# A change to a kernel

A Trainium2 kernel in Tile. Each change is traced through the code before it is run; then its result is given, and at the end why.

## The inputs

From the reference program:

~~~python
D_MODEL = 1024
BATCH = 1
SEQ = 1024
DEPTH = 2
CTX_LEN = 256
GRID_W = 64
Q_BLOCK = 128
ROPE_BASE = 10000.0
EPS = 1e-6
GQA_HEADS = 8
GQA_KV_HEADS = 2
GQA_HEAD_DIM = 64
MLA_HEADS = 8
MLA_Q_RANK = 256
MLA_KV_RANK = 128
MLA_NOPE_DIM = 64
MLA_ROPE_DIM = 32
MLA_V_DIM = 64
ATTN_WIDTH = GQA_HEADS * GQA_HEAD_DIM + MLA_HEADS * MLA_V_DIM
ATTN_SPLITS = (GQA_HEADS * GQA_HEAD_DIM, GQA_KV_HEADS * GQA_HEAD_DIM, GQA_KV_HEADS * GQA_HEAD_DIM,
               MLA_Q_RANK, MLA_KV_RANK, MLA_ROPE_DIM, ATTN_WIDTH)
ATTN_IN = (GQA_HEADS + 2 * GQA_KV_HEADS) * GQA_HEAD_DIM + MLA_Q_RANK + MLA_KV_RANK + MLA_ROPE_DIM + ATTN_WIDTH
HY_WIDTH = D_MODEL
HY_ORDER = 2
HY_SHORT = 3
HY_BANDS = 16
HY_EMB = 1 + 2 * HY_BANDS
HY_FFN = 64
HY_FAST_DECAY = 0.3
HY_SLOW_DECAY = 1.5
HY_DECAY_TARGET = 1e-2
kernel_name = "hybrid_gqa_mla_hyena_prefix_dit"
~~~

The reference program's inputs, by name, type and shape:

~~~text
x: float32 [1, 1024, 1024]
c: float32 [1, 1024]
ctx: float32 [1, 256, 1024]
c_ctx: float32 [1024]
ada_w: float32 [2, 1024, 3072]
ada_b: float32 [2, 3072]
norm_w: float32 [2, 1024]
attn_w_in: float32 [1, 1024, 2208]
attn_q_norm: float32 [1, 64]
attn_k_norm: float32 [1, 64]
mla_q_norm: float32 [1, 256]
mla_kv_norm: float32 [1, 128]
mla_w_uq: float32 [1, 256, 768]
mla_w_ukv: float32 [1, 128, 1024]
attn_w_out: float32 [1, 1024, 1024]
hy_w_in: float32 [1, 1024, 4096]
hy_conv_w: float32 [1, 3, 3072]
hy_conv_b: float32 [1, 3072]
hy_ffn_w1: float32 [1, 33, 64]
hy_ffn_b1: float32 [1, 64]
hy_ffn_w2: float32 [1, 64, 64]
hy_ffn_b2: float32 [1, 64]
hy_ffn_w3: float32 [1, 64, 4096]
hy_ffn_b3: float32 [1, 4096]
hy_freq: float32 [1, 64]
hy_skip: float32 [1, 2, 1024]
hy_w_out: float32 [1, 1024, 1024]
final_norm_w: float32 [1024]
~~~

## The kernel

This version passes the check below. Parts that the changes do not touch are left out, as marked.

~~~python
from collections import deque
from contextlib import ExitStack
import numpy as np
import concourse.bass as bass
import concourse.tile as tile
from concourse import mybir
F32 = mybir.dt.float32
F32R = mybir.dt.float32r
AF = mybir.ActivationFunctionType
ALU = mybir.AluOpType
AX = mybir.AxisListType
PSUM = bass.MemoryType.PSUM
DRAM = bass.MemoryType.DRAM
P = 128
D = 1024
T = 1024
NT = 8
NC = 2
NK = 8
KEYS = 1280
EPS = 1e-6
SC_A = 64.0 ** -0.5
SC_M = 96.0 ** -0.5
PI_IN = 3.1415925
C1 = 6.28125
C2 = 0.0019350051879882812
# ... lines 27 to 32 stand in the diff
    def __init__(self):
        self.now = 0.0
# ... lines 35 to 41 stand in the diff
            r = next(s[2])
        except StopIteration:
            self.live.remove(s)
            return
        if callable(r):
            s[4] = r
            s[3] = self.now
# ... lines 49 to 54 stand in the diff
                if s[4] is not None and s[4]():
                    s[4] = None
                    s[3] = max(s[3], self.now)
            ok = [s for s in self.live if s[4] is None]
            if not ok:
# ... lines 60 to 66 stand in the diff
    nc.tensor.matmul(ps, lh, rh, start=start, stop=False)
    nc.tensor.matmul(ps, lh, rl, start=False, stop=False)
    nc.tensor.matmul(ps, ll, rh, start=False, stop=stop)
def f(ap):
    return ap.bitcast(F32)
def backbone(tc, I, out, dbg=None):
    nc = tc.nc
    es = ExitStack()
    def pool(name, side="left", **k):
        return tc.tile_pool(name=name, bufs=1, side=side, reuse_waits="tile", **k)
    def dump(name, ap):
        if dbg is not None and name in dbg:
            nc.sync.dma_start(dbg[name], ap)
    psum = es.enter_context(tc.tile_pool(name="psum", bufs=1, space=PSUM))
    dram = es.enter_context(tc.tile_pool(name="dram", bufs=1, space=DRAM))
    cp = es.enter_context(pool("const"))
    cnt = [0]
    def nm(s):
        cnt[0] += 1
        return f"{s}_{cnt[0]}"
    def pw():
        return psum.tile([P, 1024], F32, tag="w", bufs=2, name=nm("pw"))
    banks = deque(["t0", "t1", "c", "v"])
    def bank(t):
        return psum.tile([P, 512], F32, tag=t, bufs=1, name=nm("pq"))
    def pq():
        t = banks.popleft()
        banks.append(t)
        return bank(t)
    def staged(cost, write, read, delay=EV):
        got = []
        def claim():
            if banks:
                got.append(banks.popleft())
            return bool(got)
# ... lines 102 to 108 stand in the diff
    Kd = dram.tile([2, NT, P, 2048], F32, tag="Kd", name="Kd")
    zd = dram.tile([NT, P, T], F32, tag="zd", name="zd")
    gbd = dram.tile([2, D], F32, tag="gbd", name="gbd")
    ident = cp.tile([P, P], F32, tag="ident", name="ident")
    ones = cp.tile([P, P], F32, tag="ones", name="ones")
    nc.vector.memset(ones, 1.0)
    eps = cp.tile([P, 1], F32, tag="eps", name="eps")
    nc.vector.memset(eps, EPS)
    def colvec(pl, src, n, name):
        t = pl.tile([P, n], F32, tag=name, name=name)
        nc.scalar.dma_start(t, src.rearrange("(k p) -> p k", p=P))
        return t
    def rstd_of(pl, ssq, n, d, name):
        s = pl.tile([P, n], F32, tag="rs_s", bufs=3, name=nm(name))
        nc.scalar.activation(s, ssq, AF.Sqrt, bias=eps, scale=1.0 / d)
        r = pl.tile([P, n], F32, tag="rs_r", bufs=4, name=nm(name))
        nc.vector.reciprocal(r, s)
        return r
    ada = {}
    done = set()
    S = Streams()
    def ada_layer(pl, layer, who, bufs):
        w = I["ada_w"][layer].rearrange("(p k) n -> p k n", k=NK)
        bT = pl.tile([P, 2, NK], F32, tag="adab", bufs=1, name=nm("adab"))
        for i in range(2):
            nc.sync.dma_start(bT[:, i], I["ada_b"][layer, i * D:(i + 1) * D].rearrange("(k p) -> p k", p=P))
        ps = psum.tile([P, 512], F32, tag="c", bufs=1, name=nm("pada"))
        wts = []
# ... lines 137 to 143 stand in the diff
        yield 0, 2.5
        for j in range(2 * NK):
            load()
            for i in range(2):
                r_ = 64 * (j % 2) + 32 * i
# ... lines 149 to 155 stand in the diff
        for j in range(4):
            nc.tensor.transpose(ps[:, j * P:(j + 1) * P], row[:, j * P:(j + 1) * P], ident)
        pv = ps.rearrange("p (j i r) -> p i j r", i=4, r=32)
        yield 0.43, 0.3
        for r, n_ in enumerate(who):
            sh = cp.tile([P, NK], F32, tag=f"sh{n_}{layer}", name=f"sh{n_}{layer}")
            nc.vector.tensor_tensor(sh.rearrange("p (i j) -> p i j", j=4), pv[:, 0:2, :, r],
                                    bT[:, 0].rearrange("p (i j) -> p i j", j=4), ALU.add)
            sc = cp.tile([P, NK], F32, tag=f"sc{n_}{layer}", name=f"sc{n_}{layer}")
            nc.vector.tensor_tensor(sc.rearrange("p (i j) -> p i j", j=4), pv[:, 2:4, :, r],
                                    bT[:, 1].rearrange("p (i j) -> p i j", j=4), ALU.add)
            nc.vector.scalar_tensor_tensor(sc, sc, 1.0, nwT[layer], ALU.add, ALU.mult)
            ada[n_, layer, "shift"], ada[n_, layer, "scale"] = sh, sc
        done.add(("ada", layer))
    def ada_gate(pl, layer, bufs):
        w = I["ada_w"][layer].rearrange("(p k) n -> p k n", k=NK)
        ps = psum.tile([P, 512], F32, tag="c", bufs=1, name=nm("pada"))
        wts = []
# ... lines 174 to 180 stand in the diff
        yield 0, 2.5
        for k in range(NK):
            load()
            for i in range(2):
# ... lines 185 to 191 stand in the diff
        for i in range(2):
            r_ = slice(32 * i, 32 * i + 1)
            nc.vector.tensor_tensor(gb[r_], ps[r_], gb[r_], ALU.add)
            nc.sync.dma_start(gbd[layer:layer + 1, 512 * i:512 * i + 512], gb[r_])
    def modulate_T(pl, xr, hi, lo, t0, A, S):
        n = len(xr)
        W = n * P
        for k in range(NK):
            ps = pq()
            for i, t in enumerate(xr):
                nc.tensor.transpose(ps[:, i * P:(i + 1) * P], t[:, k * P:(k + 1) * P], ident)
            hv = hi[:, k, t0:t0 + W]
            nc.scalar.activation(hv, ps[:, :W], AF.Identity, bias=S[:, k:k + 1], scale=A[:, k:k + 1])
            raw = pl.tile([P, W], F32, tag="mraw", bufs=2, name=nm("mraw"))
            nc.vector.tensor_scalar(raw, ps[:, :W], A[:, k:k + 1], S[:, k:k + 1], ALU.mult, ALU.add)
            nc.gpsimd.tensor_tensor(lo[:, k, t0:t0 + W], raw, f(hv), ALU.subtract)
    def sum_sq(pl, xt, bufs=3):
        ssq = pl.tile([P, 1], F32, tag="ssq", bufs=4, name=nm("ssq"))
        xr = pl.tile([P, D], F32, tag="xr", bufs=bufs, name=nm("xr"))
        nc.scalar.activation(xr, xt, AF.Square, accum_out=ssq)
        return xr, rstd_of(pl, ssq, 1, D, "rx")
    def normalise(pl, xt, bufs=3):
        xr, r = sum_sq(pl, xt, bufs)
        nc.gpsimd.tensor_scalar(xr, xt, r, 0.0, ALU.mult, ALU.add)
        return xr
    ph = ExitStack()
    hp = ph.enter_context(pool("h", "right"))
    h0h = hp.tile([P, NK, T], F32R, tag="h0h", name="h0h")
    h0l = hp.tile([P, NK, T], F32R, tag="h0l", name="h0l")
    phx = ExitStack()
    hxp = phx.enter_context(pool("hx", "right"))
    hxh = hxp.tile([P, NK, 256], F32R, tag="hxh", name="hxh")
    hxl = hxp.tile([P, NK, 256], F32R, tag="hxl", name="hxl")
    ENG = {mybir.EngineType.PE, mybir.EngineType.Activation, mybir.EngineType.DVE, mybir.EngineType.Pool}
# ... lines 226 to 232 stand in the diff
    Hl = fp.tile([P, 16, P], F32R, tag="Hl", name="Hl")
    ind = fp.tile([34, P], F32R, tag="ind", name="ind")
    FKc = fp.tile([P, P], F32, tag="FK", name="FKc")
    FBk = fp.tile([P, 16, P], F32, tag="FBk", name="FBk")
    tng = fp.tile([P, 16], F32, tag="tng", name="tng")
    CB = 256
    b4s = [fp.tile([34, CB], F32R, tag=f"b4{i}", name=f"b4{i}") for i in range(2)]
    coef = {}
    def coefs(p):
        if p >= NT:
            return
        c = slice(p * P, p * P + P)
        w3v = I["hy_ffn_w3"][0].rearrange("k (o d c) -> d k o c", o=2, d=2)
        w3r = fp.tile([P, CB], F32, tag="w3r", bufs=1, name=nm("w3r"))
        for h in range(2):
            nc.sync.dma_start(w3r[64 * h:64 * h + 64, :].rearrange("k (o c) -> k o c", o=2), w3v[h][:, :, c])
        b3r = fp.tile([2, CB], F32, tag="b3r", bufs=1, name=nm("b3r"))
        nc.sync.dma_start(b3r.rearrange("d (o c) -> d o c", o=2), I["hy_ffn_b3"][0].rearrange("(o d c) -> d o c", o=2, d=2)[:, :, c])
        dl = fp.tile([P, P], F32, tag="dlt", bufs=2, name=nm("dlt"))
        nc.sync.dma_start(dl, I["absd"][c].partition_broadcast(P))
        coef[p] = [w3r, b3r, dl]
    def split_coefs(p):
        w3r, b3r, dl = coef[p]
        w3h = fp.tile([P, CB], F32R, tag="w3h", bufs=2, name=nm("w3h"))
        w3l = fp.tile([P, CB], F32R, tag="w3l", bufs=2, name=nm("w3l"))
        nc.scalar.copy(w3h, w3r)
        nc.gpsimd.tensor_tensor(w3l, w3r, f(w3h), ALU.subtract)
        b4 = b4s[p % 2]
        if p < 2:
            nc.vector.memset(f(b4), 0.0)
# ... lines 263 to 269 stand in the diff
        nc.sync.dma_start(emb, I["emb"])
        w1 = mp.tile([33, 64], F32, tag="w1", name="w1")
        nc.sync.dma_start(w1, I["hy_ffn_w1"][0])
        w2 = mp.tile([P, 64], F32, tag="w2", name="w2")
        fr = mp.tile([P, 1], F32, tag="fr", name="fr")
        b1 = mp.tile([P, 1], F32, tag="b1", name="b1")
        b2 = mp.tile([P, 1], F32, tag="b2", name="b2")
        hs = (slice(0, 64), slice(64, 128))
        for t, n_ in ((b1, "hy_ffn_b1"), (fr, "hy_freq")):
            for h in hs:
# ... lines 280 to 282 left out
        for h in hs:
            nc.sync.dma_start(w2[h, :], I["hy_ffn_w2"][0])
            nc.sync.dma_start(b2[h, :], I["hy_ffn_b2"].rearrange("a p -> p a"))
        coefs(0)
        nc.sync.dma_start(tng, I["tneg"])
        indr = mp.tile([34, P], F32, tag="indr", name="indr")
        nc.sync.dma_start(indr, I["ind"])
        nc.sync.dma_start(FKc, I["FK"])
        nc.sync.dma_start(ident, I["ident"])
# ... lines 292 to 301 stand in the diff
            k = mp.tile([P, 512], F32, tag="sk", bufs=2, name=nm("sk"))
            nc.vector.tensor_scalar(k, a, 1.0 / (2 * np.pi), MAGIC, ALU.mult, ALU.add)
            nc.vector.tensor_scalar(k, k, MAGIC, 0.0, ALU.subtract, ALU.add)
            for c in (C1, C2, C3):
# ... lines 306 to 509 stand in the diff
        nc.sync.dma_start(dbg["Kd"], Kd)
    ck_es = ExitStack()
    ckp = ck_es.enter_context(pool("ck"))
    ckh = ckp.tile([P, KEYS], F32R, tag="ckh", name="ckh")
    ckl = ckp.tile([P, KEYS], F32R, tag="ckl", name="ckl")
    kpe = ckp.tile([P, KEYS], F32R, tag="kpe", name="kpe")
    gt_es = ExitStack()
    gtp = gt_es.enter_context(pool("gate"))
    gT = gtp.tile([P, NK, T], F32, tag="gT", name="gT")
    pp_es = ExitStack()
    pp = pp_es.enter_context(pool("pout"))
    NKT = NC + NT
    pA = pp.tile([P, NKT, 288], F32, tag="pA", name="pA")
    pB = pp.tile([P, NKT, 128], F32, tag="pB", name="pB")
    pC = pp.tile([P, NT, 256], F32, tag="pC", name="pC")
    pD = pp.tile([P, NT, 512], F32, tag="pD", name="pD")
# ... lines 526 to 531 left out
    def evac(dst, src):
        flip[0] ^= 1
        if flip[0]:
            nc.scalar.copy(dst, src)
        else:
            nc.vector.tensor_copy(dst, src)
    def banks4():
        flip[0] ^= 1
        if flip[0]:
            return [pq() for _ in range(4)]
        return [ps[:, c:c + 512] for ps in (pw(), pw()) for c in (0, 512)]
    wp_es = [None, None]
    halves = {}
    def load_half(ci, hf):
        w, cols, _ = chunks[ci]
        if hf == 0 and ci == 0:
            wp_es[0] = ExitStack()
            wp_es[1] = wp_es[0].enter_context(pool("wa"))
        wp = wp_es[1]
        W = 320
        wh = wp.tile([P, 4, W], F32R, tag="wh", bufs=3, name=nm("wh"))
        wl = wp.tile([P, 4, W], F32R, tag="wl", bufs=3, name=nm("wl"))
        for k in range(4):
# ... lines 555 to 557 left out
            nc.scalar.copy(wh[:, k, :w], r[:, :w])
            nc.gpsimd.tensor_tensor(wl[:, k, :w], r[:, :w], f(wh[:, k, :w]), ALU.subtract)
        halves[ci, hf] = (wh, wl)
    def in_chunks():
        load_half(0, 0)
        load_half(0, 1)
        for ci in range(4):
            w, _, outs = chunks[ci]
            tiles = ([("x", t) for t in range(NC)] if ci < 2 else []) + [("l", t) for t in range(NT)]
# ... lines 567 to 569 left out
            for gi, g in enumerate(groups):
                bk = banks4()
                for hf in range(2):
# ... lines 573 to 575 left out
                    for (who, t), ps in zip(g, bk):
                        hh, hl = (hxh, hxl) if who == "x" else (h0h, h0l)
                        for k in range(4):
                            c = slice(t * P, (t + 1) * P)
                            mm3(nc, ps[:, :w], hh[:, 4 * hf + k, c], hl[:, 4 * hf + k, c], wh[:, k, :w], wl[:, k, :w],
                                hf == 0 and k == 0, hf == 1 and k == 3)
                        if hf == 1:
                            for dst, c0, at, n in outs:
                                if dst is pC and who == "x":
                                    continue
                                tt = t + NC if dst in (pA, pB) and who == "l" else t
                                evac(dst[:, tt, c0:c0 + n], ps[:, at:at + n])
                        yield 12 * w / 2400, 0
            if ci == 1:
                phx.close()
            done.add(("chunk", ci))
        wp_es[0].close()
        yield from gates()
    def gates():
        with pool("wg") as wp:
            wt = {}
            def load(i):
                if i < 8:
                    r = wp.tile([P, NK, P], F32, tag="wr", bufs=2, name=nm("wr"))
                    nc.sync.dma_start(r, win[:, :, 1184 + i * P:1184 + (i + 1) * P])
                    wh = wp.tile([P, NK, P], F32R, tag="wh", bufs=2, name=nm("wh"))
                    wl = wp.tile([P, NK, P], F32R, tag="wl", bufs=2, name=nm("wl"))
                    nc.scalar.copy(wh, r)
                    nc.gpsimd.tensor_tensor(wl, r, f(wh), ALU.subtract)
                    wt[i] = wh, wl
            load(0)
            for i in range(8):
                load(i + 1)
                wh, wl = wt.pop(i)
                ps = pw()
                for hf in range(2):
                    c = slice(hf * 512, (hf + 1) * 512)
                    for k in range(NK):
                        mm3(nc, ps[:, c], wh[:, k], wl[:, k], h0h[:, k, c], h0l[:, k, c], k == 0, k == NK - 1)
# ... lines 615 to 618 left out
    rp_es = ExitStack()
    tabs = {}
    def rope(rp, dst, x, n, h, C_, S_, hq):
        w = 4 * hq
        t1 = rp.tile([P, 1280], F32, tag="rt1", bufs=1, name=nm("rt1"))[:, :n * h * w].rearrange("p (t h e) -> p t h e", h=h, e=w)
        t2 = rp.tile([P, 1024], F32, tag="rt2", bufs=1, name=nm("rt2"))[:, :n * h * w].rearrange("p (t h e) -> p t h e", h=h, e=w)
        for hf in range(2):
            b_ = 2 * hq * hf
            for a_ in range(2):
                o_ = slice(b_ + a_ * hq, b_ + (a_ + 1) * hq)
                i_ = slice(b_ + (1 - a_) * hq, b_ + (2 - a_) * hq)
                nc.gpsimd.tensor_tensor(t2[:, :, :, o_], x[:, :, :, i_], S_[:, :, o_].unsqueeze(2).to_broadcast([P, n, h, hq]), ALU.mult)
        nc.vector.tensor_tensor(t1, x, C_.unsqueeze(2).to_broadcast([P, n, h, w]), ALU.mult)
        nc.vector.tensor_tensor(dst, t1, t2, ALU.add)
    def sumsq(rp, ss, x, m, d):
        sq = rp.tile([P, 1280], F32, tag="rt1", bufs=1, name=nm("hsq"))[:, :m * d].rearrange("p (m e) -> p m e", e=d)
        nc.scalar.activation(sq.rearrange("p m e -> p (m e)") if len(x.shape) == 2 else sq, x, AF.Square)
        nc.vector.tensor_reduce(ss, sq, AX.X, ALU.add)
    def elementwise():
        yield lambda: ("chunk", 1) in done
        rp = rp_es.enter_context(pool("rope", "right"))
        cs = rp.tile([P, 2, NT, 64], F32, tag="cs", name="cs")
        nc.sync.dma_start(cs[:, 0], I["cosA"])
        nc.sync.dma_start(cs[:, 1], I["sinA"])
        csK = rp.tile([P, 2, NT, 32], F32, tag="csK", name="csK")
# ... lines 644 to 654 left out
        tbk = rp.tile([P, 2, NT, 64], F32, tag="tbk", name="tbk")
        for a_ in range(2):
            nc.gpsimd.tensor_tensor(tbk[:, a_], cs[:, a_], wvs["k"][:, a_:a_ + 1].to_broadcast([P, NT, 64]), ALU.mult)
# ... lines 658 to 719 left out
    def latents():
        yield lambda: "ckv" in done and ("chunk", 3) in done
        yield 0, 2.0
        for t0, t1 in KB3:
            c = slice(t0 * P, t1 * P)
            W = (t1 - t0) * P
# ... lines 726 to 733 left out
        for t0, t1 in KB3:
            c = slice(t0 * P, t1 * P)
            W = (t1 - t0) * P
# ... lines 737 to 745 left out
    with tc.manual_schedule(engines=ENG):
# ... lines 747 to 766 left out
    QA, QB = {}, {}
    def stacks():
# ... lines 769 to 771 left out
        for t0, t1 in KB3:
            c = slice(t0 * P, t1 * P)
            W = (t1 - t0) * P
# ... lines 775 to 801 left out
    with tc.manual_schedule(engines=ENG):
# ... lines 803 to 815 left out
    def attention():
# ... lines 817 to 820 left out
        def keys_of(kind, h):
# ... lines 822 to 824 left out
            ka, kb, kc = box["K", h]
            return ka, QA[h], lambda gi, cs: [(kb, QB[h][:, cs]), (ka, QA[h][:, cs]), (kc, QA[h][:, cs])]
        mxs = {}
        def max_piece(gi, p):
            kind, h, q = groups[gi]
            K, Q, _ = keys_of(kind, h)
# ... lines 831 to 857 left out
        accs, pvs = {}, {}
        def pv(gi, s, PT, j):
# ... lines 860 to 865 left out
        def add(gi, s, PT, prev):
            if s == 1:
                accs[gi] = ap_.tile([P, 2, 512], F32, tag="acc", bufs=1, name=nm("acc"))
                nc.gpsimd.tensor_tensor(accs[gi], prev, PT, ALU.add)
            elif s in (2, 3):
                nc.gpsimd.tensor_tensor(accs[gi], accs[gi], PT, ALU.add)
            elif s == 4:
                nc.vector.tensor_tensor(accs[gi], accs[gi], PT, ALU.add)
                a = accs[gi]
                accs[gi] = ap_.tile([P, 512], F32, tag="acs", bufs=1, name=nm("acs"))
                nc.vector.tensor_tensor(accs[gi], a[:, 0], a[:, 1], ALU.add)
        Rs = {}
        def sums(gi):
# ... lines 879 to 906 left out
        for gi, (kind, h, q) in enumerate(groups):
# ... lines 908 to 913 left out
            for s in range(5):
# ... lines 915 to 918 left out
                cost = 0
# ... lines 920 to 934 left out
                PT = ap_.tile([P, 2, 512], F32, tag="PT", bufs=5, name=nm("PT"))
# ... lines 936 to 973 left out
    def key_stack(h):
        ka, kb, kc = box["K", h]
        src = I["w_ukv"]
# ... lines 977 to 995 left out
    def mla_prep():
# ... lines 997 to 1024 left out
        def nope(pr):
# ... lines 1026 to 1029 left out
            for hf in range(2):
                ps = mm_uq(wh, wl, hf)
                c = slice(hf * 512, hf * 512 + 512)
                for i in range(2):
                    b_ = slice(64 * i, 64 * i + 64)
                    A, B = QA[2 * pr + i], QB[2 * pr + i]
# ... lines 1036 to 1062 left out
        def pe_out(j, hs):
            for hf in range(2):
                c = slice(hf * 512, hf * 512 + 512)
                ph_, pl2 = box["pe", j, hf]
                for h in hs:
                    s_ = slice(32 * h, 32 * h + 32)
                    A, B = QA[4 * j + h], QB[4 * j + h]
# ... lines 1070 to 1151 left out
    with tc.manual_schedule(engines=ENG):
# ... lines 1153 to 1162 left out
    with pool("outp") as op:
# ... lines 1164 to 1174 left out
        def tail(t, ps):
            xt = ckp.tile([P, KEYS], F32, tag="ckh", bufs=1, name=nm("xt"))[:, :D]
            x1 = ckp.tile([P, KEYS], F32, tag="ckl", bufs=1, name=nm("x1"))[:, :D]
            nc.sync.dma_start(xt, xsrc[t])
            nc.vector.tensor_tensor(x1, ps, gb0, ALU.mult)
            nc.gpsimd.tensor_tensor(x1, x1, xt, ALU.add)
            nc.sync.dma_start(x1d[t], x1)
            if t > 1:
                yield lambda: ("tr", t // 2 - 1) in done
            xrs[t] = normalise(op, x1, 2)
            if t % 2 == 0:
                return
            yield 0, 6.5
            xr = [xrs.pop(t - 1), xrs.pop(t)]
            t0 = (t - 1) * P
            A, Sh = ada["l", 1, "scale"], ada["l", 1, "shift"]
            for k in range(NK):
                ps = pq()
                for i in range(2):
                    nc.tensor.transpose(ps[:, i * P:(i + 1) * P], xr[i][:, k * P:(k + 1) * P], ident)
                hv = h1h[:, k, t0:t0 + 256]
                nc.scalar.activation(hv, ps[:, :256], AF.Identity, bias=Sh[:, k:k + 1], scale=A[:, k:k + 1])
                raw = op.tile([P, 256], F32, tag="mraw", bufs=2, name=nm("mraw"))
                nc.vector.tensor_scalar(raw, ps[:, :256], A[:, k:k + 1], Sh[:, k:k + 1], ALU.mult, ALU.add)
                nc.gpsimd.tensor_tensor(h1l[:, k, t0:t0 + 256], raw, f(hv), ALU.subtract)
                yield 0.22, 0
            done.add(("tr", t // 2))
# ... lines 1202 to 1215 left out
        with tc.manual_schedule(engines=ENG):
# ... lines 1217 to 1221 left out
    done = set()
# ... lines 1223 to 1249 left out
    S = Streams()
# ... lines 1251 to 1291 left out
        nc.scalar.activation(u, ps, AF.Identity, bias=cw[:, 3, ct:ct + 1], scale=cw[:, 1, ct:ct + 1])
# ... lines 1293 to 1310 left out
    def conv(z, o, b):
        yield take("aT")
        free["aT"] -= 1
        aT = yp.tile([P, 16, P], F32, tag="caT", bufs=1, name=nm("caT"))
# ... lines 1315 to 1324 left out
        aus, Ks, A1s = {}, {}, {}
        skp = yp.tile([P, P], F32, tag="skp", bufs=2, name=nm("skp"))
        nc.sync.dma_start(skp, I["hy_skip"][0, o, b * P:(b + 1) * P].partition_broadcast(P))
        def load(uc):
            us = slice(4 * uc, 4 * uc + 4)
            au = yp.tile([P, 4, P], F32, tag="cau", bufs=2, name=nm("cau"))
            for i in range(4):
                u = 4 * uc + i
                nc.sync.dma_start(au[:, i, :], aT[8 * u:8 * u + 8, :, :])
            K = yp.tile([P, 2, 4, P], F32, tag="K", bufs=2, name=nm("K"))
            for h in range(2):
                nc.sync.dma_start(K[64 * h:64 * h + 64], Kv[:, :, us, :])
            if uc == 0:
                nc.sync.dma_start(K[64:65, 0, 0, :], Kd[o, b, 64:65, 0:P])
                nc.gpsimd.memset(K[0:1, 1, 0, :], 0.0)
                nc.gpsimd.memset(K[64:65, 1, 0, :], 0.0)
            nc.gpsimd.tensor_tensor(K[:, 0], K[:, 0], skp.unsqueeze(1).to_broadcast([P, 4, P]), ALU.add)
            aus[uc], Ks[uc] = au, K
        def spectrum(uc):
            au, K = aus.pop(uc), Ks.pop(uc)
# ... lines 1345 to 1347 left out
            pv = ps.rearrange("p (u c) -> p u c", c=P)
# ... lines 1349 to 1358 left out
        for uc in range(5):
# ... lines 1360 to 1393 left out
        for q in range(2):
# ... lines 1395 to 1397 left out
            pv = ps.rearrange("p (g c) -> p g c", c=P)
# ... lines 1399 to 1424 left out
    with tc.manual_schedule(engines=ENG):
# ... lines 1426 to 1430 left out
    with pool("fin") as op:
# ... lines 1432 to 1439 left out
        gb1 = op.tile([P, D], F32, tag="gb", name="gb1")
        nc.sync.dma_start(gb1, gbd[1].partition_broadcast(P))
        fw = op.tile([P, D], F32, tag="fw", name="fw")
# ... lines 1443 to 1445 left out
        for t in range(NT):
# ... lines 1447 to 1452 left out
            xt = op.tile([P, D], F32, tag="xt", bufs=2, name=nm("xt"))
# ... lines 1454 to 1472 left out
def constants():
    W = lambda num, den: np.exp(-2j * np.pi * (np.asarray(num) % den) / den)
# ... lines 1475 to 1488 left out
    FK = np.zeros((P, P))
# ... lines 1490 to 1494 left out
    t1 = np.arange(64)
    B = np.zeros((16, 64, 2, 2, 64))
# ... lines 1497 to 1516 left out
    FBk = np.zeros((P, 16, P))
# ... lines 1518 to 1546 left out
    lo, hi = np.log(1e-2) / 1.5, np.log(1e-2) / 0.3
    absd = np.abs(np.linspace(lo, hi, 1024))
    ind = np.zeros((34, P))
# ... lines 1550 to 1564 left out
    r = dict(FA=FA, FK=FK, FB=FB, FBk=FBk, GB=GB, IA=IA, emb=emb2, tneg=tneg, absd=absd, ind=ind,
# ... lines 1566 to 1568 left out
             ident=np.eye(P))
# ... lines 1570 to 1596 left out
~~~

## The check

Each version is built for the chip and then run in the instruction-level simulator with its race detector on. The run must end, and the outputs must be finite and agree with the reference within bounds. A version can fail by a data race, a semaphore race, a deadlock, NaN or inf, wrong values, a read of memory that it has not written, or a refusal by the build. The simulator fills memory that was never written with NaN and refuses most reads of bytes that still belong to an earlier tile. Tile gives a tile its slot at its first write; tiles of one tag take their slots in the order in which the code first writes them, while other ready work may be reordered; a deadlock over slots is found when the kernel is built.

## Change 1, to the kernel above

~~~diff
--- before.py
+++ after.py
@@ -27,6 +27,7 @@
 C3 = 3.0198372195022047e-07
 MAGIC = 12582912.0
 EV = 0.1
+KB = 2
 class Ctx:
     pass
 class Streams:
@@ -35,7 +36,7 @@
         self.live = []
         self.n = 0
     def add(self, prio, gen, delay=0.0):
-        self.live.append([prio, self.n, gen, self.now + delay, None])
+        self.live.append([prio, self.n, gen, self.now + delay, None, False])
         self.n += 1
     def step(self, s):
         try:
@@ -49,6 +50,7 @@
         else:
             self.now += r[0]
             s[3] = self.now + r[1]
+            s[5] = len(r) > 2
     def run(self):
         while self.live:
             for s in sorted(self.live, key=lambda s: s[:2]):
@@ -60,7 +62,7 @@
                 raise RuntimeError("streams wait for each other")
             go = [s for s in ok if s[3] <= self.now]
             if go:
-                self.step(min(go, key=lambda s: s[:2]))
+                self.step(min(go, key=lambda s: (not s[5], s[0], s[1])))
             else:
                 self.now = min(s[3] for s in ok)
 def mm3(nc, ps, lh, ll, rh, rl, start, stop):
@@ -102,7 +104,7 @@
         yield claim
         ps = bank(got[0])
         write(ps)
-        yield cost, delay
+        yield cost, delay, True
         read(ps)
         banks.append(got[0])
     x1d = dram.tile([NT, P, D], F32, tag="x1d", name="x1d")
@@ -137,7 +139,7 @@
         def load():
             j = len(wts)
             if j < 2 * NK:
-                wts.append(pl.tile([P, D], F32, tag="xt", bufs=bufs, name=nm("adaw")))
+                wts.append(pl.tile([P, D], F32, tag="adaw", bufs=bufs, name=nm("adaw")))
                 nc.sync.dma_start(wts[j], w[:, j // 2, j % 2 * D:(j % 2 + 1) * D])
         for j in range(bufs - 1):
             load()
@@ -149,7 +151,7 @@
                 nc.tensor.matmul(ps[r_:r_ + 32, :], sT[:, j // 2, :], wts[j][:, 512 * i:512 * i + 512],
                                  start=j < 2, stop=j > 2 * NK - 3)
             yield 0.5, 0.9
-        row = pl.tile([P, D], F32, tag="xt", bufs=bufs, name=nm("adar"))[:, :512]
+        row = pl.tile([P, D], F32, tag="adaw", bufs=bufs, name=nm("adar"))[:, :512]
         nc.vector.tensor_copy(row, ps)
         yield 0, 0.8
         ps = psum.tile([P, 512], F32, tag="c", bufs=1, name=nm("pada"))
@@ -174,7 +176,7 @@
         def load():
             k = len(wts)
             if k < NK:
-                wts.append(pl.tile([P, D], F32, tag="xt", bufs=bufs, name=nm("adaw")))
+                wts.append(pl.tile([P, D], F32, tag="adaw", bufs=bufs, name=nm("adaw")))
                 nc.sync.dma_start(wts[k], w[:, k, 2 * D:3 * D])
         for k in range(bufs - 1):
             load()
@@ -185,7 +187,7 @@
                 nc.tensor.matmul(ps[32 * i:32 * i + 32, :], sT[:, k, :], wts[k][:, 512 * i:512 * i + 512],
                                  start=k == 0, stop=k == NK - 1)
             yield 0.5, 0.9
-        gb = pl.tile([P, D], F32, tag="xt", bufs=bufs, name=nm("adag"))[:, :512]
+        gb = pl.tile([P, D], F32, tag="adaw", bufs=bufs, name=nm("adag"))[:, :512]
         for i in range(2):
             nc.sync.dma_start(gb[32 * i:32 * i + 1], I["ada_b"][layer:layer + 1, (4 + i) * 512:(5 + i) * 512])
         yield 0, 2.2
@@ -226,7 +228,7 @@
     fp_es = ExitStack()
     fp = fp_es.enter_context(pool("filt", "right"))
     craw = fp.tile([P, 2, NK], F32, tag="craw", name="craw")
-    sT = cp.tile([P, NK, 32], F32, tag="sT", name="sT")
+    sT = fp.tile([P, NK, 32], F32, tag="sT", name="sT")
     nc.vector.memset(sT, 0.0)
     nwT = []
     Hh = fp.tile([P, 16, P], F32R, tag="Hh", name="Hh")
@@ -263,7 +265,67 @@
         nc.scalar.copy(b4[0:2], b3r)
         nc.vector.tensor_tensor(b4[32:34], b3r, f(b4[0:2]), ALU.subtract)
         coef[p] = w3h, w3l, b4, dl
-    def mlp():
+    pre_es = ExitStack()
+    pre = pre_es.enter_context(pool("pre"))
+    xsrcs = [src[t] for src, n in ((I["ctx"].rearrange("b (g m) d -> g m (b d)", m=P), NC),
+                                   (I["x"].rearrange("b (m g) d -> g m (b d)", g=NT), NT)) for t in range(n)]
+    rr = fp.tile([P, NC + NT], F32, tag="rr", name="rr")
+    def modulations():
+        yield from ada_layer(pre, 0, ("l", "x"), 3)
+        yield from ada_layer(pre, 1, ("l",), 3)
+        for i in range(2):
+            yield from ada_gate(pre, i, 3)
+    def row_stats():
+        xs = []
+        def load():
+            if len(xs) < NC + NT:
+                xt = pre.tile([P, D], F32, tag="xt", bufs=2, name=nm("xs"))
+                nc.sync.dma_start(xt, xsrcs[len(xs)])
+                xs.append(xt)
+        load()
+        yield
+        for t in range(NC + NT):
+            load()
+            nc.scalar.activation(xs[t], xs[t], AF.Square, accum_out=rr[:, t:t + 1])
+            yield
+        nc.scalar.activation(rr, rr, AF.Sqrt, bias=eps, scale=1.0 / D)
+        nc.vector.reciprocal(rr, rr)
+        yield
+    def xprep():
+        xts = []
+        def load():
+            if len(xts) < NC + NT:
+                xt = pre.tile([P, D], F32, tag="xt", bufs=2, name=nm("xt"))
+                nc.sync.dma_start(xt, xsrcs[len(xts)])
+                xts.append(xt)
+        load()
+        yield
+        for t in range(NC + NT):
+            who, t0, hi, lo = ("x", t * P, hxh, hxl) if t < NC else ("l", (t - NC) * P, h0h, h0l)
+            A, Sh = ada[who, 0, "scale"], ada[who, 0, "shift"]
+            xt = xts[t]
+            nc.vector.tensor_scalar(xt, xt, rr[:, t:t + 1], 0.0, ALU.mult, ALU.add)
+            load()
+            for k0 in (0, 4):
+                yield
+                ps = pq()
+                for i in range(4):
+                    nc.tensor.transpose(ps[:, i * P:(i + 1) * P], xt[:, (k0 + i) * P:(k0 + i + 1) * P], ident)
+                yield
+                raw = pre.tile([P, 4, P], F32, tag="mraw", bufs=2, name=nm("mraw"))
+                for i in range(4):
+                    k = k0 + i
+                    c = slice(i * P, (i + 1) * P)
+                    nc.scalar.activation(hi[:, k, t0:t0 + P], ps[:, c], AF.Identity, bias=Sh[:, k:k + 1], scale=A[:, k:k + 1])
+                    nc.vector.tensor_scalar(raw[:, i], ps[:, c], A[:, k:k + 1], Sh[:, k:k + 1], ALU.mult, ALU.add)
+                v = (slice(None), slice(k0, k0 + 4), slice(t0, t0 + P))
+                nc.gpsimd.tensor_tensor(lo[v], raw, f(hi)[v], ALU.subtract)
+    def pull(g, n=1):
+        for _ in range(n):
+            next(g, None)
+    mods, stats, toks = modulations(), row_stats(), xprep()
+    banks.remove("c")
+    with tc.manual_schedule(engines=ENG):
         mp_es = ExitStack()
         mp = mp_es.enter_context(pool("mlp", "right"))
         emb = mp.tile([33, 2, 1024], F32, tag="emb", name="emb")
@@ -292,10 +354,9 @@
         nwT.extend(colvec(cp, I["norm_w"][i], NK, f"nwT{i}") for i in range(2))
         for i in range(2):
             nc.scalar.activation(sT[:, :, i], craw[:, i, :], AF.Silu)
-        done.add("x0")
+        pull(mods)
         Hr = mp.tile([P, 16, P], F32, tag="Hr", name="Hr")
         nc.gpsimd.memset(Hr, 0.0)
-        yield 0, 2.5
         def sin_arg(ps, b_):
             a = mp.tile([P, 512], F32, tag="sa", bufs=2, name=nm("sa"))
             nc.vector.tensor_scalar(a, ps, b_, fr, ALU.add, ALU.mult)
@@ -306,204 +367,146 @@
                 nc.vector.scalar_tensor_tensor(a, k, -c, a, ALU.mult, ALU.add)
             nc.vector.tensor_scalar(a, a, PI_IN, -PI_IN, ALU.min, ALU.max)
             return a
-        h1s, as_ = {}, {}
+        args = {}
         for q in (1, 0):
             ps = pq()
             for h in range(2):
                 nc.tensor.matmul(ps[64 * h:64 * h + 64, :], w1, emb[:, h, q * 512:(q + 1) * 512], start=True, stop=True)
-            as_[q] = sin_arg(ps, b1)
-            yield 1.0, 0
+            args[q] = sin_arg(ps, b1)
+        pss = {}
         for q in (1, 0):
             h1 = mp.tile([P, 512], F32, tag="h1", bufs=2, name=nm("h1"))
-            nc.scalar.activation(h1, as_[q], AF.Sin)
-            h1s[q] = h1
+            nc.scalar.activation(h1, args[q], AF.Sin)
+            pss[q] = pq()
+            for h in hs:
+                nc.tensor.matmul(pss[q][h, :], w2[h, :], h1[h, :], start=True, stop=True)
         nc.scalar.copy(ind, indr)
         split_coefs(0)
-        done.add("mlp1")
-        yield 0, 4.0
-        for q in (1, 0):
-            ps = pq()
-            for h in hs:
-                nc.tensor.matmul(ps[h, :], w2[h, :], h1s[q][h, :], start=True, stop=True)
-            as_[q] = sin_arg(ps, b2)
-            yield 1.0, 2.0
-        nc.sync.dma_start(FBk, I["FBk"])
-        for q in (1, 0):
+        pull(mods, 8)
+        decs = {}
+        def hidden(q):
             c = slice(8 * q, 8 * q + 8)
             for h in hs:
-                nc.scalar.activation(Hr[h, c, h], as_[q][h, :].rearrange("p (g m) -> p g m", m=64), AF.Sin)
+                nc.scalar.activation(Hr[h, c, h], args[q][h, :].rearrange("p (g m) -> p g m", m=64), AF.Sin)
             nc.scalar.copy(Hh[:, c], Hr[:, c])
             nc.vector.tensor_tensor(Hl[:, c], Hr[:, c], f(Hh[:, c]), ALU.subtract)
-            yield 0, 1.0
+        args[1] = sin_arg(pss[1], b2)
+        hidden(1)
+        args[0] = sin_arg(pss[0], b2)
+        hidden(0)
         mp_es.close()
-        fw_box.append(fw_es.enter_context(pool("filtw", "right")))
-        yield 0, 1.0
-        done.add("mlp")
-    fw_es = ExitStack()
-    fw_box = []
-    def gen(fw):
+        nc.sync.dma_start(FBk, I["FBk"])
+        fw_es = ExitStack()
+        fw = fw_es.enter_context(pool("filtw", "right"))
         steps = [(p, gq) for p in range(NT) for gq in range(3, -1, -1)]
-        decs = {}
-        def decay(i):
-            if i < len(steps):
-                p, gq = steps[i]
-                decs[i] = fw.tile([P, 4, P], F32, tag="dec", bufs=2, name=nm("dec"))
+        aTs, accs, sums, rns, kns, pws, aus = {}, {}, {}, {}, {}, {}, {}
+        def decay(n):
+            if n < len(steps):
+                p, gq = steps[n]
+                decs[n] = fw.tile([P, 4, P], F32, tag="dec", bufs=2, name=nm("dec"))
                 for j in range(4):
-                    nc.scalar.activation(decs[i][:, j], coef[p][-1], AF.Exp,
-                                         scale=tng[:, 4 * gq + j:4 * gq + j + 1])
+                    nc.scalar.activation(decs[n][:, j], coef[p][-1], AF.Exp, scale=tng[:, 4 * gq + j:4 * gq + j + 1])
+        def taps(n):
+            p, gq = steps[n]
+            w3h, w3l, b4, _ = coef[p]
+            pws[n] = pw()
+            for i in range(4):
+                g = 4 * gq + i
+                pv = pws[n][:, i * CB:(i + 1) * CB]
+                nc.tensor.matmul(pv, ind, b4, start=True, stop=False)
+                mm3(nc, pv, Hh[:, g], Hl[:, g], w3h, w3l, False, True)
+        def decayed(n):
+            kns[n] = fw.tile([P, 1024], F32, tag="kern", bufs=KB, name=nm("kern"))
+            v = "p (g o c) -> p g o c"
+            nc.vector.tensor_tensor(kns[n].rearrange(v, g=4, o=2), pws.pop(n).rearrange(v, g=4, o=2),
+                                    decs.pop(n).unsqueeze(2).to_broadcast([P, 4, 2, P]), ALU.mult)
+        def norms(n):
+            p, gq = steps[n]
+            if gq == 3:
+                accs[p] = fw.tile([P, 1024], F32, tag="kacc", bufs=1, name=nm("kacc"))
+                nc.scalar.activation(accs[p], kns[n], AF.Abs)
+                return
+            ab = fw.tile([P, 1024], F32, tag="kabs", bufs=1, name=nm("kabs"))
+            nc.scalar.activation(ab, kns[n], AF.Abs)
+            nc.gpsimd.tensor_tensor(accs[p], accs[p], ab, ALU.add)
+            if gq == 0:
+                acc = accs.pop(p)
+                nc.gpsimd.tensor_tensor(acc[:, :512], acc[:, :512], acc[:, 512:], ALU.add)
+                sums[p] = fw.tile([P, CB], F32, tag="ksum", bufs=1, name=nm("ksum"))
+                nc.gpsimd.tensor_tensor(sums[p], acc[:, :CB], acc[:, CB:2 * CB], ALU.add)
+        def first_stage(n, j):
+            p, gq = steps[n]
+            if p not in aTs:
+                aTs[p] = fw.tile([P, 16, CB], F32, tag="aT", bufs=2, name=nm("aT"))
+            ps = pq()
+            nc.tensor.matmul(ps, FKc, kns[n][:, j * 512:(j + 1) * 512], start=True, stop=True)
+            g = 4 * gq + 2 * j
+            nc.scalar.copy(aTs[p][:, g:g + 2, :], ps.rearrange("p (g c) -> p g c", c=CB))
+        def regroup(p, uc):
+            aus[p, uc] = fw.tile([P, 4, CB], F32, tag="au", bufs=2, name=nm("au"))
+            for i in range(4):
+                u = 4 * uc + i
+                nc.sync.dma_start(aus[p, uc][:, i, :], aTs[p][8 * u:8 * u + 8, :, :])
+        def second_stage(p, uc, j):
+            ps = pq()
+            for i in range(2):
+                nc.tensor.matmul(ps[:, i * CB:(i + 1) * CB], FBk[:, 4 * uc + 2 * j + i, :], aus[p, uc][:, 2 * j + i, :],
+                                 start=True, stop=True)
+            return ps
+        def spectra(p, uc, j, ps):
+            kc = fw.tile([P, 2, 2, P], F32, tag="kc", bufs=2, name=nm("kc"))
+            nc.vector.tensor_tensor(kc.rearrange("p h u c -> p u h c"), ps.rearrange("p (u h c) -> p u h c", h=2, c=P),
+                                    rns[p].rearrange("p (h c) -> p h c", c=P).unsqueeze(1).to_broadcast([P, 2, 2, P]), ALU.mult)
+            u0 = 4 * uc + 2 * j
+            nc.sync.dma_start(Kd[:, p, :, u0 * P:(u0 + 2) * P].rearrange("h p f -> p h f"), kc.rearrange("p h u c -> p h (u c)"))
         coefs(1)
         decay(0)
-        for n, (p, gq) in enumerate(steps):
-            if gq == 3:
-                w3h, w3l, b4, dl = coef[p]
-                if p > 1:
-                    yield lambda: ("B", p - 2) in done
-                aT = fw.tile([P, 16, CB], F32, tag="aT", bufs=2, name=nm("aT"))
-                acc = fw.tile([P, 1024], F32, tag="kacc", bufs=1, name=nm("kacc"))
-            ps = pw()
-            for i in range(4):
-                g = 4 * gq + i
-                pv = ps[:, i * CB:(i + 1) * CB]
-                nc.tensor.matmul(pv, ind, b4, start=True, stop=False)
-                mm3(nc, pv, Hh[:, g], Hl[:, g], w3h, w3l, False, True)
-            yield 1.71, 2.0
-            kn = fw.tile([P, 1024], F32, tag="kern", bufs=3, name=nm("kern"))
-            nc.vector.tensor_tensor(kn.rearrange("p (g o c) -> p g o c", g=4, o=2), ps.rearrange("p (g o c) -> p g o c", g=4, o=2),
-                                    decs.pop(n).unsqueeze(2).to_broadcast([P, 4, 2, P]), ALU.mult)
+        N = len(steps)
+        for n in range(N + 6):
+            p, q = n // 4, n % 4
+            pb, ub = divmod(n - 6, 4)
+            if n < N:
+                taps(n)
             decay(n + 1)
-            if gq == 3:
-                nc.scalar.activation(acc, kn, AF.Abs)
-            else:
-                ab = fw.tile([P, 1024], F32, tag="kabs", bufs=1, name=nm("kabs"))
-                nc.scalar.activation(ab, kn, AF.Abs)
-                nc.gpsimd.tensor_tensor(acc, acc, ab, ALU.add)
-            if gq == 0:
-                nc.gpsimd.tensor_tensor(acc[:, :512], acc[:, :512], acc[:, 512:], ALU.add)
-                sums = fw.tile([P, CB], F32, tag="ksum", bufs=1, name=nm("ksum"))
-                nc.gpsimd.tensor_tensor(sums, acc[:, :CB], acc[:, CB:2 * CB], ALU.add)
-                S.add(6, tail(fw, p, aT, sums, kn), 2.0)
-                coefs(p + 2)
-                coef.pop(p)
-            else:
-                S.add(2, first_stage(aT, kn, 4 * gq), 6.0)
-            if gq == 2 and p + 1 < NT:
-                split_coefs(p + 1)
-    def first_stage(aT, kn, g0):
-        for j in range(2):
-            yield from staged(
-                0.86, lambda ps: nc.tensor.matmul(ps, FKc, kn[:, j * 512:(j + 1) * 512], start=True, stop=True),
-                lambda ps: nc.scalar.copy(aT[:, g0 + 2 * j:g0 + 2 * j + 2, :], ps.rearrange("p (g c) -> p g c", c=CB)))
-    def tail(fw, p, aT, sums, kn):
-        yield from first_stage(aT, kn, 0)
-        aus = {}
-        def load(uc):
-            au = fw.tile([P, 4, CB], F32, tag="au", bufs=2, name=nm("au"))
-            for i in range(4):
-                u = 4 * uc + i
-                nc.sync.dma_start(au[:, i, :], aT[8 * u:8 * u + 8, :, :])
-            aus[uc] = au
-        yield lambda: p == 0 or ("B", p - 1) in done
-        load(0)
-        load(1)
-        yield 0, 4.0
-        rn = fw.tile([P, CB], F32, tag="rn", bufs=2, name=nm("rn"))
-        yield from staged(0.43, lambda ps: nc.tensor.matmul(ps[:, :CB], ones, sums, start=True, stop=True),
-                          lambda ps: nc.vector.reciprocal(rn, ps[:, :CB]))
-        for uc in range(4):
-            au = aus.pop(uc)
-            for j in range(2):
-                def second(ps):
-                    for i in range(2):
-                        nc.tensor.matmul(ps[:, i * CB:(i + 1) * CB], FBk[:, 4 * uc + 2 * j + i, :], au[:, 2 * j + i, :],
-                                         start=True, stop=True)
-                def out(ps):
-                    kc = fw.tile([P, 2, 2, P], F32, tag="kc", bufs=2, name=nm("kc"))
-                    nc.vector.tensor_tensor(kc.rearrange("p h u c -> p u h c"), ps.rearrange("p (u h c) -> p u h c", h=2, c=P),
-                                            rn.rearrange("p (h c) -> p h c", c=P).unsqueeze(1).to_broadcast([P, 2, 2, P]), ALU.mult)
-                    u0 = 4 * uc + 2 * j
-                    nc.sync.dma_start(Kd[:, p, :, u0 * P:(u0 + 2) * P].rearrange("h p f -> p h f"),
-                                      kc.rearrange("p h u c -> p h (u c)"))
-                yield from staged(0.85, second, out)
-            if uc < 2:
-                load(uc + 2)
-        done.add(("B", p))
-    xsrcs = (("x", I["ctx"].rearrange("b (g m) d -> g m (b d)", m=P), NC),
-             ("l", I["x"].rearrange("b (m g) d -> g m (b d)", g=NT), NT))
-    def row_stats(ap):
-        ssq = fp.tile([P, NC + NT], F32, tag="ssq", name="ssq")
-        srcs = [src[t] for _, src, nt in xsrcs for t in range(nt)]
-        xs = []
-        def load():
-            xt = ap.tile([P, D], F32, tag="xt", bufs=4, name=nm("xs"))
-            nc.sync.dma_start(xt, srcs[len(xs)])
-            xs.append(xt)
-        for t in range(3):
-            load()
-        yield 0, 2.5
-        for t in range(NC + NT):
-            if len(xs) < NC + NT:
-                load()
-            nc.scalar.activation(xs[t], xs[t], AF.Square, accum_out=ssq[:, t:t + 1])
-            yield 0, 1.5
-        rr = fp.tile([P, NC + NT], F32, tag="rr", name="rr")
-        nc.scalar.activation(rr, ssq, AF.Sqrt, bias=eps, scale=1.0 / D)
-        nc.vector.reciprocal(rr, rr)
-        rst.extend(rr[:, t:t + 1] for t in range(NC + NT))
-    rst = []
-    def xprep(xp):
-        srcs = [src[t] for _, src, nt in xsrcs for t in range(nt)]
-        xts = []
-        def load():
-            if len(xts) < NC + NT:
-                xt = xp.tile([P, D], F32, tag="xt", bufs=4, name=nm("xt"))
-                nc.sync.dma_start(xt, srcs[len(xts)])
-                xts.append(xt)
-        load()
-        load()
-        yield 0, 3.0
-        for (who, _, nt), hi, lo in zip(xsrcs, (hxh, h0h), (hxl, h0l)):
-            A, Sh = ada[who, 0, "scale"], ada[who, 0, "shift"]
-            for t in range(0, nt, 2):
-                t_ = t + (NC if who == "l" else 0)
-                xs = xts[t_:t_ + 2]
-                load()
-                load()
-                for i, xt in enumerate(xs):
-                    nc.vector.tensor_scalar(xt, xt, rst[t_ + i], 0.0, ALU.mult, ALU.add)
-                    yield 0, 1.0
-                t0 = t * P
-                for k in range(NK):
-                    hv = hi[:, k, t0:t0 + 256]
-                    raw = xp.tile([P, 256], F32, tag="mraw", bufs=2, name=nm("mraw"))
-                    def write(ps):
-                        for i in range(2):
-                            nc.tensor.transpose(ps[:, i * P:(i + 1) * P], xs[i][:, k * P:(k + 1) * P], ident)
-                    def read(ps):
-                        nc.scalar.activation(hv, ps[:, :256], AF.Identity, bias=Sh[:, k:k + 1], scale=A[:, k:k + 1])
-                        nc.vector.tensor_scalar(raw, ps[:, :256], A[:, k:k + 1], Sh[:, k:k + 1], ALU.mult, ALU.add)
-                    yield from staged(0.22, write, read)
-                    yield 0, 0.5
-                    nc.gpsimd.tensor_tensor(lo[:, k, t0:t0 + 256], raw, f(hv), ALU.subtract)
-    def tokens():
-        with pool("ada0") as ap:
-            yield lambda: "x0" in done
-            yield from ada_layer(ap, 0, ("l", "x"), 4)
-            yield from row_stats(ap)
-        with pool("xprep") as xp:
-            yield from xprep(xp)
-            yield from ada_layer(xp, 1, ("l",), 4)
-            for i in range(2):
-                yield from ada_gate(xp, i, 4)
-            banks.append("c")
-    def filters():
-        yield lambda: "mlp" in done
-        yield from gen(fw_box[0])
-    banks.remove("c")
-    S.add(-1, mlp(), 0)
-    S.add(5, filters(), 0)
-    S.add(7, tokens(), 0)
-    with tc.manual_schedule(engines=ENG):
-        S.run()
+            if n >= 6:
+                ps0 = second_stage(pb, ub, 0)
+            if n < N:
+                decayed(n)
+            if n >= 6:
+                spectra(pb, ub, 0, ps0)
+            if n < N:
+                norms(n)
+            if 0 < n <= N:
+                first_stage(n - 1, 0)
+                first_stage(n - 1, 1)
+            if n >= 6:
+                ps1 = second_stage(pb, ub, 1)
+            if n >= 5 and n - 5 < 4 * NT:
+                if (n - 5) % 4 == 0:
+                    pn = pq()
+                    r = (n - 5) // 4
+                    nc.tensor.matmul(pn[:, :CB], ones, sums.pop(r), start=True, stop=True)
+                    rns[r] = fw.tile([P, CB], F32, tag="rn", bufs=2, name=nm("rn"))
+                    nc.vector.reciprocal(rns[r], pn[:, :CB])
+                regroup(*divmod(n - 5, 4))
+            if n >= 6:
+                spectra(pb, ub, 1, ps1)
+            if n < N:
+                if q == 1 and p + 1 < NT:
+                    split_coefs(p + 1)
+                if q == 2 and p + 2 < NT:
+                    coefs(p + 2)
+            pull(mods, 3 if n >= N or n < 3 else 1)
+            if n < 12:
+                pull(stats)
+            if n == 12:
+                pull(toks)
+            if 12 < n < 33:
+                pull(toks, 2)
+        for g in (mods, stats, toks):
+            assert next(g, g) is g
+    banks.append("c")
+    pre_es.close()
     fw_es.close()
     fp_es.close()
     if dbg is not None and "Kd" in dbg:
~~~

### Trace

1. Hunks, in order.
 - `KB = 2`. Streams gain a sixth field, and `staged` yields a third item.
 - `ada_layer` and `ada_gate` move from tag `xt` to tag `adaw`.
 - `sT` moves from `cp` to `fp`.
 - A new pool `pre` holds `adaw` (3), `xt` (2), `mraw` (2) and `adab`. A new tile `rr` is in `fp`.
 - Streams `mlp`, `gen`, `tail`, `row_stats` and `tokens` become straight code in one `manual_schedule` block, with generators `mods`, `stats` and `toks` advanced by `pull`.
 - PSUM: `pq()` rotates over `t0`, `t1`, `v`, because `banks.remove("c")` comes first. `pw` has 2 slots, and `mods` uses `c`.

2. Streams edit. `self.live.append([... None, False])` gives six fields and `s[5] = len(r) > 2` writes the last. Entries that yield pairs give False, and the key `(not s[5], s[0], s[1])` sorts. Nothing indexes beyond 5.

3. Do the generators finish? `ada_layer` yields 1+16+1+1 = 19 times and `ada_gate` 1+8+1 = 10, so `mods` has 58 yields. The calls are 1+8+9 (n=0..2)+29 (n=3..31)+18 (n=32..37) = 65, which is enough. `stats` has 12 yields and 12 calls, so the assert's `next(g, g)` returns g. `toks` has 1+10·4 = 41 yields and 1+20·2 = 41 calls, so the assert makes call 42, which emits the last evacuation and then returns g. All asserts hold, and that last work is still inside the `with` block.

4. Are `ada` and `rr` written before `toks` reads them? Layer 0 finishes on `mods` call 20. Calls reach 9 before the loop, 18 after n=2 and 20 at n=4. `stats` call 12, at n=11, runs the Sqrt and reciprocal over all ten columns that the `accum_out` writes filled. `toks` first reads both on call 2, at n=13. `nwT` and `sT` are filled before the first `pull(mods)`.

5. SBUF space at the peak, in bytes per partition.
 - `h0h`, `h0l`, `hxh`, `hxl`: 65536+16384 = 81920.
 - `fp`: craw 64, sT 1024, Hh+Hl 16384, ind+FK 1024, FBk 8192, tng 64, b4 2048, w3r+b3r 2048, dlt 1024, w3h+w3l 4096, rr 64 (40 padded), total 36032.
 - `fw`: dec 4096, kern 8192, kacc+kabs 8192, ksum 1024, aT 32768, au 8192, rn 2048, kc 4096, total 68608.
 - `pre`: 12288+8192+4096+64 = 24640.
 - `cp`: ident+ones 1024, eps 32, nwT 64, six sh/sc 192, total 1312.
 The sum is 212512. The Trainium skill's SBUF page gives about 208 KiB usable, 212992. It fits with a few hundred bytes left, a thin margin. `mp` needs only about 30 KiB and closes before `fw` opens.

6. The filter pipeline's slots.
 - `kern`, 2 slots: `decayed(n)` writes and `first_stage(n-1)` reads in the same trip, so tile n+1 takes the slot of n-1, whose readers are already issued.
 - `dec`, 2 slots: `decay(n+1)` precedes `decayed(n)`, so two are live.
 - `aT[p]` is first written at n=4p+1. The last `regroup` of p-2 is at n=4p, so the slot's readers precede.
 - `au`: `regroup` n-5 takes the slot of n-7, read up to trip n-1.
 - `rn`: r+1 is written at n=4r+9 while r is still read there, and two slots cover both.
 - `dlt`: `coefs(p+2)` at n=4p+2 follows `decay(4p+3)` in that trip.
 - `w3h`: `split_coefs(p+1)` at n=4p+1 takes the slot of p-1.
 - `ksum`: written at n=4p+3, read at 4p+5, next written at 4p+7.

7. The `pre` slots. `stats` holds tile t while loading t+1, and the slot's old user t-1 is already squared. `xprep` calls `load()` after the scale of t, when both transposes of t-1 are issued. `adaw` has two loads ahead of the current one. The `row` and `gb` tiles follow their group's matmuls.

8. PSUM in the MLP prelude: the four `pq()` calls take t0, t1, v, t0. The first t0 was read by `sin_arg` before the fourth. Within a filter trip, each `pq()` tile is read before three more are taken: `ps0` by `spectra(pb, ub, 0, ps0)`, the first-stage banks by their `scalar.copy`, and `ps1` with at most `pn` in between.

9. The `toks` PSUM tile is different. Its code is `ps = pq()`, four transposes, `yield`, then the reads. Call 1 is at n=12. At n=13, call 2 stops before `pq()`, and call 3 takes a bank, transposes and yields. So trip 13 ends with a filled, unread bank. Does trip 14 come back to it before call 4 reads it?

10. Trip 13 takes banks relative to a rotation X, Y, Z: `second_stage` 0 X, first stage Y and Z, `second_stage` 1 X, `pn` Y (13-5 = 8, divisible by 4), `toks` Z. Trip 14: `second_stage` 0 X, first stage j=0 Y, first stage j=1 Z. This third call is `bank(t)` on the held tag, with `bufs=1`. `pq()` does `popleft` and immediate `append`, so it does not notice a held bank. Only `staged`, which pops and returns the bank after `read(ps)`, protects this, and the new code no longer uses it here.

11. Consequence, with the written order kept on the engines named in `ENG`.
 - PE: the first-stage matmul into the new Z tile needs the old Z tile released.
 - Release needs call 4's `nc.scalar.activation(hi...)` and `nc.vector.tensor_scalar(raw...)`, written at the end of trip 14.
 - ACT: those activations stand behind `nc.scalar.copy(aTs[p]...)` of this same first stage, which waits for the blocked matmul.
 - DVE: `tensor_scalar(raw...)` stands behind `spectra(pb, ub, 1, ps1)`, whose matmuls follow the blocked one on PE.
 That is a cycle.

12. Could a reorder break it? Call 4's activations depend only on the transposes, so hoisting them above the copy would free Z. But the block is `tc.manual_schedule(engines=ENG)`, with PE, Activation and DVE in `ENG`; its name and explicit interleaving point to written order being kept. The `claim` logic in `staged` also guards against exactly this reuse. The remaining doubt is how strictly that order is kept.

13. Later trips repeat the pattern: each holds one of three banks across four or five `pq()` calls.

14. Weighed: data arrives before its reads, counts close, and space fits narrowly. The first fault expected is the slot cycle on the `pq` bank at trip 14, found during the build. The next risk is that thin SBUF margin. The forecast is a deadlock.

Verdict before the run: it deadlocks (chance of passing: 27 in 100).

### Result

The version deadlocked.

~~~text
DeadlockException: Deadlock detected!
Tile pq_230_1099 (needed by I-1100, InstMatmult from kernel.py::442) is waiting for a slot of tag 't1' of pool 'psum' (bufs=1); all of that tag's slots are held by pq_222_1058.
Tile au_250_1184 (needed by I-1185, InstDMACopy from kernel.py::449) is waiting for a slot of tag 'au' of pool 'filtw' (bufs=2); all of that tag's slots are held by au_216_1037, au_232_1105.
Tile adaw_252_1192 (needed by I-1193, InstDMACopy from kernel.py::143) is waiting for a slot of tag 'adaw' of pool 'pre' (bufs=3); all of that tag's slots are held by adaw_202_984, adaw_220_1051, adaw_237_1120.
Tile xt_254_1207 (needed by I-1208, InstDMACopy from kernel.py::299) is waiting for a slot of tag 'xt' of pool 'pre' (bufs=2); all of that tag's slots are held by xt_203_988, xt_221_1056.
Tile w3r_301_1415 (needed by I-1416, InstDMACopy from kernel.py::250) is waiting for a slot of tag 'w3r' of pool 'filt' (bufs=1); all of that tag's slots are held by w3r_234_1113.
Tile b3r_302_1418 (needed by I-1419, InstDMACopy from kernel.py::252) is waiting for a slot of tag 'b3r' of pool 'filt' (bufs=1); all of that tag's slots are held by b3r_235_1116.
Tile dlt_303_1420 (needed by I-1421, InstDMACopy from kernel.py::254) is waiting for a slot of tag 'dlt' of pool 'filt' (bufs=2); all of that tag's slots are held by dlt_176_869, dlt_236_1118.
If the tiles on a line above must be live at the same time, raise bufs= for their tag or give some of them another tag.
  line 1596, in kernel: with tile.TileContext(nc) as tc:
~~~

## Trying a fix

Steps 9 to 11 found it. `pq_222_1058`, numbered just after `xt_221_1056`, is the `xprep` tile left unread at the end of trip 13. `pq_230_1099` is trip 14's first-stage tile for j=1, on the same tag `t1`. A repair must pair each fill with its read in one trip.

~~~diff
--- before.py
+++ after.py
@@ -501,5 +501,5 @@
                 pull(stats)
             if n == 12:
-                pull(toks)
+                pull(toks, 2)
             if 12 < n < 33:
                 pull(toks, 2)
~~~

Call 2 now falls in trip 12, after `rr` is complete at n=11. Every later trip makes an odd call, which fills a bank, and the even call that reads it, so no bank is held between trips. The count is 2+40 = 42 calls for 41 yields; the last call ends the generator and the assert still holds. The other slots have their readers written first. What remains is the faults that the deadlock hid. Chance of passing: 85 in 100.

The patched version passed the check.

The run confirms that the cycle is gone and nothing was hidden behind it, though not on a chip. The patch cures the fault, giving up the work between fill and read. "must pair" is too strong: withholding the tag would do. "Every later trip" means 13 to 32. "no bank is held between trips" is false of `c`, which `mods` holds outside the rotation. `pq()` itself remains unguarded.

## Why change 1 failed

When the rotation returns to a single-slot tag, no reader of the old tile may stand behind work that waits for the new writer; otherwise the new writer waits for reads that stand behind its own dependants. Writing the readers first is the simple way to keep this. The rule comes from `bank(t)` with `bufs=1` and from the written order kept under `manual_schedule`. `pq()` appends its tag at once and ignores pending readers. Before the change, `xprep` went through `staged`, which kept the tag out of `banks` until `read(ps)`.

On a chip. The build stops while the instructions are being ordered, so no program exists and nothing reaches a chip.

The trace in hindsight. The forecast was right, by the true cause. Steps 9 to 11 decided it: the held bank, the rotation X, Y, Z, and the wait of the second first-stage matmul.

Step 1 is false in "A new tile `rr` is in `fp`": the old `row_stats` already allocated `rr` from `fp`; the change moves that allocation out of `row_stats` and drops `ssq`.

Step 13 is false in "each holds one of three banks across four or five `pq()` calls". The hold begun in trip 32 (call 41) lasts until the assert's call 42. It spans trips 33 to 37, which take 3+2+2+2+2 = 11 banks.

Step 12 rested on a guess, that `manual_schedule` keeps written order; the deadlock is consistent with it. Step 12 is also false in "hoisting them above the copy would free Z": by step 11, Z is released only after the `nc.vector.tensor_scalar(raw...)` reads as well, and these stand behind `spectra(pb, ub, 1, ps1)` on DVE. The thin margin of steps 5 and 14 held: the patched version passed with the same pools and tiles.

To carry over. When a generator that fills a PSUM bank before a `yield` and reads it after is interleaved by hand with other users of a rotating set of single-slot tags, count the bank requests between the fill and the read in written order. If the rotation returns to that tag first, and the read stands behind the blocked work on its engines, the slot wait closes a cycle.
